# A change to a kernel

A Trainium2 kernel in raw Bass. Each change is traced through the code before it is run; then its result is given, and at the end why.

## The inputs

From the reference program:

~~~python
D_MODEL = 1024
BATCH = 1
SEQ = 256
DEPTH = 2
N_MIXERS = 2
N_ATTN_LAYERS = (DEPTH + 1) // 2
N_MLSTM_LAYERS = DEPTH // 2
DA_HEADS = 8
DA_HEAD_DIM = 64
DA_V_DIM = 2 * DA_HEAD_DIM
DA_PROJ = 3 * DA_HEADS * 2 * DA_HEAD_DIM
Q_BLOCK = 128
REL_BUCKETS = 32
REL_MAX_DIST = 128
ML_HEADS = 4
ML_V_DIM = D_MODEL // ML_HEADS
ML_QK_DIM = ML_V_DIM // 2
ML_CHUNK = 64
CONV_WIDTH = 4
ML_QK_WIDTH = 2 * ML_HEADS * ML_QK_DIM
ML_V_WIDTH = ML_HEADS * ML_V_DIM
ML_PROJ = ML_QK_WIDTH + 2 * ML_V_WIDTH + 2 * ML_HEADS
D_FF = 4 * D_MODEL
EPS = 1e-6
DEPTH_2 = 1
PLE_DIM = 256
RET_HEADS = 4
RET_QK_DIM = 256
RET_V_DIM = 512
RET_CHUNK = 128
MLA_HEADS = 8
MLA_NOPE_DIM = 128
MLA_ROPE_DIM = 64
MLA_QK_DIM = MLA_NOPE_DIM + MLA_ROPE_DIM
MLA_V_DIM = 128
MLA_Q_LORA = 384
MLA_KV_LORA = 256
ATTN_BLOCK = 128
D_FF_2 = 4 * D_MODEL
ROPE_BASE = 10000.0
RMS_EPS = 1e-6
RET_QK_W = RET_HEADS * RET_QK_DIM
RET_V_W = RET_HEADS * RET_V_DIM
MLA_V_W = MLA_HEADS * MLA_V_DIM
def setup_inputs(seed=0):
    out = dict(first_inputs(seed))
    for name, value in second_inputs(seed + 1).items():
        if name != "x":
            out[name + "_2"] = value
    return out
def setup_inputs(seed=0):
    import zlib
    import numpy as np
    out = dict(_drawn_inputs(seed))
    spreads = {}
    factors = {'mlstm_b_i': 64.0,
     'mlstm_conv_b': 8.0,
     'mlstm_head_norm': 2.814,
     'ret_norm_2': 10.796,
     'q_lat_norm_2': 8.0,
     'kv_lat_norm_2': 4.75,
     'q_norm_2': 8.0,
     'k_norm_2': 8.0,
     'norm_ple_2': 146.935,
     'norm_mlp_2': 3.539}
    for name, (base, spread) in spreads.items():
        noise = np.random.default_rng([zlib.crc32(name.encode()), seed]).standard_normal(out[name].shape)
        drawn = base * np.exp(spread * noise) if base else spread * noise
        out[name] = __import__('jax').numpy.asarray(drawn.astype(out[name].dtype))
    for name, factor in factors.items():
        out[name] = (out[name] * factor).astype(out[name].dtype)
    return out
~~~

## The kernel

This version passes the check below. Parts that the changes do not touch are left out, as marked.

~~~python
import math
from contextlib import ExitStack
import numpy as np
import concourse.bass as bass
from concourse import mybir
F32 = mybir.dt.float32
F32R = mybir.dt.float32r
BF16 = mybir.dt.bfloat16
I32 = mybir.dt.int32
ALU = mybir.AluOpType
ACT = mybir.ActivationFunctionType
AXIS = mybir.AxisListType.X
P = 128
S = 256
TT = S // P
D = 1024
DC = D // P
FF = 4 * D
HALF = 512
EPS = 1e-6
NEG = -1e30
UNIT = 1024
RING = 8
AHEAD = 6
AHEAD_0 = AHEAD - 1
DA_H, DA_D = 8, 64
ML_H, ML_QK, ML_V = 4, 128, 256
CONV = 4
RET_H, RET_QK, RET_V = 4, 256, 512
MLA_H, NOPE, ROPE = 8, 128, 64
MLA_QK = NOPE + ROPE
Q_LORA, KV_LORA = 384, 256
# ... lines 33 to 40 left out
GAIN = {}
for _name, _rows in GAIN_ROWS:
    GAIN[_name] = sum(r for n, r in GAIN_ROWS[:len(GAIN)])
assert sum(r for _, r in GAIN_ROWS) == P
# ... lines 45 to 72 left out
def schedule(w):
    groups, stream = {}, []
    count = [0]
    def group(name, weight, col, ncols, source, nchunks, act, dve, rows=0, per=2, last=None):
        groups[name] = dict(index=len(groups), units=[], ncols=ncols, source=source, act=act, dve=dve,
                            weight=weight, col=col, nchunks=nchunks, rows=rows, per=per)
        if weight is not None:
            chunks(name, 0, nchunks if last is None else last)
    def chunks(name, first, last):
        g, c = groups[name], first
        while c < last:
            n = min(g["per"], last - c)
            src = g["weight"][g["rows"] + c * P:g["rows"] + (c + n) * P, g["col"]:g["col"] + g["ncols"]]
            g["units"].append((count[0], c, n))
            stream.append(("unit", count[0], src.rearrange("(c p) n -> p c n", p=P), n, g["ncols"]))
            count[0] += 1
            c += n
    def swap_pairs():
        group(f"none{len(groups)}", None, 0, 0, None, 0, 0, 0)
# ... lines 92 to 97 left out
    for name, col in (("q0", 0), ("k0", D), ("q1", HALF), ("k1", D + HALF), ("v0", 2 * D), ("v1", 2 * D + HALF)):
        group(name, qkv, col, HALF, "x0", DC, 2, 0)
    for n in range(2):
        group(f"ao{n}", w["attn_w_out"], n * HALF, HALF, "oT", DC, 0, 0, last=0)
# ... lines 102 to 106 left out
    group("gate", ml, 3 * D, 2 * ML_H, "x2", DC, 2, 0, per=8, last=0)
    group("mq", ml, 0, HALF, "x2", DC, 2, 0, last=DC - 2)
    chunks("gate", 0, DC)
    chunks("mq", DC - 2, DC)
    for name, col in (("mk", HALF), ("mv0", D), ("mv1", D + HALF), ("mo0", 2 * D), ("mo1", 2 * D + HALF)):
        group(name, ml, col, HALF, "x2", DC, 2, 0)
    for n in range(2):
        group(f"mw{n}", w["mlstm_w_out"], n * HALF, HALF, "yT", DC, 0, 0, last=DC // 2)
# ... lines 115 to 119 left out
    at = np.cumsum([0, D, D, 2 * D, 2 * D, Q_LORA, KV_LORA + ROPE, D, D]).tolist()
    group("cq", win, at[4], Q_LORA, "x5", DC, 2, 0, last=DC // 2)
    group("ckv", win, at[5], KV_LORA + ROPE, "x5", DC, 2, 0, last=DC // 2)
    for name in ("cq", "ckv"):
        chunks(name, DC // 2, DC)
    for name, col in (("rq0", at[0]), ("rq1", at[0] + HALF), ("rk0", at[1]), ("rk1", at[1] + HALF)):
        group(name, win, col, HALF, "x5", DC, 2, 0)
    for n in range(3):
        group(f"uq{n}", w["w_uq_2"], n * HALF, HALF, "latq", Q_LORA // P, 2, 0)
    for n in range(4):
        group(f"ukv{n}", w["w_ukv_2"], n * HALF, HALF, "latkv", KV_LORA // P, 2, 0)
    for n in range(4):
        group(f"rv{n}", win, at[2] + n * HALF, HALF, "x5", DC, 2, 0)
        if n:
            group(f"ret{n - 1}", None, 0, HALF, None, 0, 2, 2)
    group("rg0", win, at[3], HALF, "x5", DC, 2, 0)
    group("ret3", None, 0, HALF, None, 0, 2, 2)
    for n in range(1, 4):
        group(f"rg{n}", win, at[3] + n * HALF, HALF, "x5", DC, 2, 0)
    for name, col in (("gm0", at[7]), ("gm1", at[7] + HALF), ("gr0", at[6]), ("gr1", at[6] + HALF)):
        group(name, win, col, HALF, "x5", DC, 2, 0)
    for n in range(2):
        group(f"br{n}", w["w_br_2"], n * HALF, HALF, "roT", 2 * DC, 0, 2)
    for n in range(2):
        group(f"bm{n}", w["w_bm_2"], n * HALF, HALF, "moT", DC, 0, 2)
    for n in range(2):
        group(f"wo{n}", w["w_o_2"], n * HALF, HALF, "mixT", DC, 0, 0, last=DC // 2 if n == 0 else 2)
    for n in range(2):
        chunks(f"wo{n}", DC // 2 if n == 0 else 2, DC)
    mlp(2, w["w_up_2"], w["w_down_2"])
    assert groups["ao1"]["index"] % 2 and groups["mw1"]["index"] % 2 and groups["wo1"]["index"] % 2
# ... lines 151 to 157 stand in the diff
        act, dve = act + g["act"], dve + g["dve"]
        g["act_end"], g["dve_end"] = act, dve
        by_index.append(g)
    return groups, by_index, stream, mlps
def turns():
    order = [("gains0", 1, 0)]
    def split(name, chunks, c=0):
        for n in chunks:
            order.append((f"{name}.{c}", n, n))
# ... lines 167 to 203 left out
    split("x7", pairs)
    table, act, dve = {}, 0, 0
    for i, (name, a, d) in enumerate(order):
        table[name] = dict(index=i, act=act, dve=dve, act_end=act + a, dve_end=dve + d)
        act, dve = act + a, dve + d
    by_index = [table[name] for name, _, _ in order]
# ... lines 210 to 218 left out
def build(nc, w, out):
    groups, group_list, stream, mlps = schedule(w)
    turn, turn_list = turns()
    total_units = stream[-1][1] + 1
    NX = 8
    with ExitStack() as ctx:
        def sb(name, shape, dt=F32, scope=ctx):
            return scope.enter_context(nc.sbuf_tensor(name, [P, *shape], dt))
        def sem(name):
            return ctx.enter_context(nc.semaphore(name))
        x = sb("x", [TT, D])
        with ExitStack() as ph:
            raw = sb("raw", [RING, UNIT], scope=ph)
        w_lo = sb("w_lo", [RING, UNIT], F32R)
        w_hi = sb("w_hi", [RING, UNIT], F32R)
        a_both = sb("a_both", [DC, 2, S], F32R)
        a_hi, a_lo = (a_both[:, :, i, :] for i in range(2))
# ... lines 236 to 244 left out
        rstd = sb("rstd", [NX, TT])
# ... lines 246 to 288 left out
        with ExitStack() as ph:
# ... lines 290 to 299 left out
            gate = sb("gate", [TT, D], scope=ph)
# ... lines 301 to 376 left out
        score = ctx.enter_context(nc.psum_tensor("score", [P, 2, HALF], F32))
        down = [pair[1], score]
        ups = [pair[0], turn_ps]
        landed = [sem(f"landed{i}") for i in range(RING)]
        hi_ready = sem("hi_ready")
        lo_ready = sem("lo_ready")
        unit_used = sem("unit_used")
        group_act = sem("group_act")
# ... lines 385 to 461 left out
        l_norm = sem("l_norm")
        lq_ready = sem("lq_ready")
        lk_ready = sem("lk_ready")
        l_scored = sem("l_scored")
        l_masked = sem("l_masked")
        l_maxed = sem("l_maxed")
        l_exped = sem("l_exped")
        l_reced = sem("l_reced")
        gated = sem("gated")
# ... lines 471 to 478 stand in the diff
                ins.then_inc(step, 1)
                count[0] += 1
                return count[0]
            def wait(n=None):
                eng.wait_ge(step, count[0] if n is None else n)
            return mark, wait
        def gain_source(name):
            flat = w[name].rearrange("a b -> (a b)") if len(w[name].shape) == 2 else \
                w[name].rearrange("a b c -> (a b c)")
# ... lines 488 to 491 left out
        def wait_group(eng, name):
            eng.wait_ge(unit_used, groups[name]["units"][-1][0] + 1)
        def group_ps(name):
            return pair[groups[name]["index"] % 2]
# ... lines 496 to 499 left out
        OPERAND = {"x0": (a_hi, a_lo, 0), "x2": (a_hi, a_lo, 0), "x5": (a_hi, a_lo, 0), "x7": (a_hi, a_lo, 0),
                   "oT": (o_hi, o_lo, 0), "yT": (y_hi, y_lo, 0), "latq": (lat_hi, lat_lo, 0),
                   "latkv": (lat_hi, lat_lo, Q_LORA // P), "roT": (b_hi, b_lo, 0), "moT": (a_hi, a_lo, 0),
                   "mixT": (b_hi, b_lo, 0), "pT": (p_hi, p_lo, 0)}
        SPLIT = {"x0": (a_hi, a_lo, "attn_norm", 0), "x1": (a_hi, a_lo, "mlp_norm", 0),
                 "x2": (a_hi, a_lo, "mlstm_norm", 0), "x3": (a_hi, a_lo, "mlp_norm", DC),
                 "x5": (a_hi, a_lo, "norm_mix_2", 0), "x6": (a_hi, a_lo, "norm_mlp_2", 0),
                 "x7": (a_hi, a_lo, "norm_ple_2", 0), "oT": (o_hi, o_lo, "attn_subln", None),
                 "yT": (y_hi, y_lo, "mlstm_head_norm", 0),
                 "lat": (lat_hi, lat_lo, "q_lat_norm_2", 0), "roT": (b_hi, b_lo, "ret_norm_2", 0),
                 "moT": (a_hi, a_lo, None, 0), "mixT": (b_hi, b_lo, None, 0), "pT": (p_hi, p_lo, None, 0)}
        def split_parts(name):
            base, c0 = name.split(".")
            hi, lo, g, at = SPLIT[base]
            c0 = int(c0)
            n = turn[name]["act_end"] - turn[name]["act"]
            for j in range(n):
                c = c0 + j
                scale = None if g is None else gain(g, 0 if at is None else at + c)
                yield turn_bank(name)[:, j * S:(j + 1) * S], hi[:, c, :], lo[:, c, :], scale
        def run_group(name, each, slots=None, part=slice(None)):
            for n, unit in list(enumerate(groups[name]["units"]))[part]:
                each(unit)
                if slots and n in slots:
                    slots[n]()
        def ao_units(dense, slots):
            for (n, u), slot in zip(AO_UNITS, slots):
                dense(f"ao{n}", slot and {u: slot}, slice(u, u + 1))
        def x_version(v, nblocks=4):
            return 4 * (v - 1) + nblocks
        block = ctx.enter_context(nc.Block())
        @block.sync
        def _(sp):
            def load_x(n):
                cols = slice(n * HALF, (n + 1) * HALF)
                src = w["x"][0, :, cols].rearrange("(t p) n -> p t n", p=P)
                sp.dma_start(x[:, :, cols], src).then_inc(x_loaded[n], 16)
            load_x(0)
            def load(k, src, chunks, ncols, it=None):
                if it is not None or k >= RING:
                    used = k - RING + 1
                    sp.wait_ge(unit_used, used if it is None else it * RING + used)
                dst = raw[:, k % RING, 0:chunks * ncols].rearrange("p (c n) -> p c n", n=ncols)
                sp.dma_start(dst, src).then_inc(landed[k % RING], 16)
            def load_up(w1, k, i, it=None):
                cols = slice(i * HALF, (i + 1) * HALF) if it is None else bass.ds(it * HALF, HALF)
                rows = w1.rearrange("(c p) n -> p c n", p=P)
                for u in range(4):
                    load(k + u, rows[:, 2 * u:2 * u + 2, cols], 2, HALF, it)
            def load_down(w2, k, i, it=None):
                for u in range(4):
                    at = i * HALF + u * P if it is None else it * HALF + (u * P - HALF)
                    src = w2[at:at + P, :] if it is None else w2[bass.ds(at, P), :]
                    load(k + u, src.rearrange("p (c n) -> p c n", c=1), 1, D, it)
            def load_small():
                for name, rows in GAIN_ROWS[1:]:
                    at = GAIN[name]
                    sp.dma_start(gain_rows[at:at + rows, :], gain_source(name)).then_inc(gains_loaded, 16)
                sp.dma_start(square[:, 1:5, :], w["c_square"][:, 1:5, :]).then_inc(squares_loaded, 16)
            for item in stream:
                if item[0] == "unit":
                    _, k, src, chunks, ncols = item
                    load(k, src, chunks, ncols)
                    if k == 0:
                        load_x(1)
                    if k == RING - 1:
                        load_small()
                else:
                    _, k, w1, w2, _ = item
                    load_up(w1, k, 0)
                    with sp.Fori(1, FF // HALF) as i:
# ... lines 571 to 582 stand in the diff
            next_turn = [0]
            def product(o, hi, lo, whi, wlo, start, stop):
                pe.matmul(o, hi, whi, start=start, stop=False)
                pe.matmul(o, hi, wlo, start=False, stop=False)
                return pe.matmul(o, lo, whi, start=False, stop=stop)
            def wait_source(source, c):
                name, j = turn_of(source, c)
                value = turn[name]["dve"] + j + 1
                if value > seen["source"]:
                    pe.wait_ge(turn_dve, value)
                    seen["source"] = value
            def open_turn(name):
                assert turn[name]["index"] == next_turn[0], name
                next_turn[0] += 1
                if turn[name]["index"] >= 2:
                    before = turn_list[turn[name]["index"] - 2]
                    if before["act_end"] > before["act"]:
                        pe.wait_ge(turn_act, before["act_end"])
# ... lines 601 to 603 left out
            def transposed(name, sources, by=ident):
                bank = open_turn(name)
                for j, src in enumerate(sources):
                    last = pe.transpose(bank[:, j * P:(j + 1) * P], src, by)
                last.then_inc(turn_filled, 1)
            def chunks_of(tile, c0, n):
                return [tile[:, tt, c * P:(c + 1) * P] for c in range(c0, c0 + n) for tt in range(TT)]
# ... lines 611 to 618 left out
            def open_pair(name):
                i = groups[name]["index"]
                if i >= 2:
                    before = group_list[i - 2]
                    if before["act"]:
                        pe.wait_ge(group_act, before["act_end"])
                    if before["dve"]:
                        pe.wait_ge(group_dve, before["dve_end"])
                return group_ps(name)
            def dense(name, slots=None, part=slice(None)):
                g = groups[name]
                ps = group_ps(name) if part.start else open_pair(name)
                hi, lo, c_at = OPERAND[g["source"]]
                ncols, last_c = g["ncols"], g["units"][-1][1] + g["units"][-1][2] - 1
                def unit(u):
                    k, c0, n = u
                    wait_source(g["source"], c0 + n - 1)
                    pe.wait_ge(lo_ready, k + 1)
                    for tt in range(TT):
                        for j in range(n):
                            c = c0 + j
                            cols = slice(j * ncols, (j + 1) * ncols)
                            rows = slice(tt * P, (tt + 1) * P)
                            last = product(ps[:, tt, 0:ncols], hi[:, c_at + c, rows], lo[:, c_at + c, rows],
                                           w_hi[:, k % RING, cols], w_lo[:, k % RING, cols], c == 0, c == last_c)
                    last.then_inc(unit_used, 1)
                run_group(name, unit, slots, part)
            def mlp(m, source, slots, last_slot, last_split=None):
# ... lines 647 to 649 left out
                def at(value, it, per):
                    return value if it is None else it * per + value
                def up_unit(k, u, pairs):
                    slot = (k + u) % RING
                    for j in range(2):
                        c = 2 * u + j
                        for i in pairs:
                            for b in range(2):
                                at_col = j * HALF + (2 * i + b) * P
                                cols = slice(at_col, at_col + P)
                                pe.matmul(ups[i][:, b, :], w_hi[:, slot, cols], a_both[:, c, :, :],
                                          start=c == 0, stop=False)
                                last = pe.matmul(ups[i][:, b, S:], w_lo[:, slot, cols], a_hi[:, c, :],
                                                 start=False, stop=c == DC - 1)
                    return last
                def up(k, h, it):
                    for u in range(4):
                        pe.wait_ge(lo_ready, at(k + u + 1, it, RING))
                        if u == 0:
                            pe.wait_ge(up_summed, at(h, it, 2))
                        up_unit(k, u, range(2)).then_inc(unit_used, 1)
                def up_first(k):
                    for u in range(4):
                        wait_source(source, 2 * u + 1)
                        pe.wait_ge(lo_ready, k + u + 1)
# ... lines 675 to 683 left out
                def down_last(k, h):
                    pe.wait_ge(lo_ready, k + 4)
                    for n in range(2):
                        cols = slice(n * HALF, (n + 1) * HALF)
                        for tt in range(TT):
                            rows = slice(tt * P, (tt + 1) * P)
                            for u in range(4):
                                slot = (k + u) % RING
                                if n == 0 and tt == 0 and u % 2 == 0:
                                    pe.wait_ge(hid_lo, h + u // 2 + 1)
                                last = product(down[n][:, tt, :], e_hi[:, u, rows], e_lo[:, u, rows],
                                               w_hi[:, slot, cols], w_lo[:, slot, cols], False, u == 3)
# ... lines 696 to 701 left out
                def down_step(k, h, it=None):
                    pe.wait_ge(hid_lo, at(h + TT, it, TT))
                    for u in range(4):
                        pe.wait_ge(lo_ready, at(k + u + 1, it, RING))
                        for tt in range(TT):
                            rows = slice(tt * P, (tt + 1) * P)
                            for n in range(2):
                                cols = slice(n * HALF, (n + 1) * HALF)
                                slot = (k + u) % RING
                                last = product(down[n][:, tt, :], h_hi[:, u, rows], h_lo[:, u, rows],
                                               w_hi[:, slot, cols], w_lo[:, slot, cols], False, False)
# ... lines 713 to 721 left out
            def warm(n):
                for _ in range(n):
                    pe.matmul(score[:, 0, :], zeros[:, 0:P], zeros[:, :], start=True, stop=True)
# ... lines 725 to 746 left out
            def qk_turns(name, n):
                if n == 0:
                    pe.wait_ge(flip_loaded, 16)
                pe.wait_ge(group_act, groups[name]["act_end"])
# ... lines 751 to 754 left out
            def da_score(h):
# ... lines 756 to 760 left out
                pe.wait_ge(turn_act, turn["k0b" if h < 4 else "k1b"]["act_end"])
                for m in range(2):
                    rows = slice(DA_D * m, DA_D * (m + 1))
# ... lines 764 to 769 left out
            def da_value(h):
                bank = open_turn(f"av{h}")
                pe.wait_ge(turn_act, turn[f"ap{h}"]["act_end"])
                pe.wait_ge(group_act, groups[f"v{h // 4}"]["act_end"])
# ... lines 774 to 801 left out
            def cumulate():
# ... lines 803 to 806 left out
                pe.matmul(score[:, 0, ML_H:2 * ML_H], triu, g_lf[:, 1, :], start=False, stop=True).then_inc(ml_cum, 1)
# ... lines 808 to 812 left out
            def conv_turn(b):
                pe.wait_ge(group_act, groups["mq" if b < 2 else "mk"]["act_end"])
                c0 = 2 * (b % 2)
                transposed(f"conv{b}", [ml_qk[:, b // 2, tt, c * P:(c + 1) * P]
                                        for c in (c0, c0 + 1) for tt in range(TT)])
            def ml_score(h):
# ... lines 819 to 825 left out
                pe.matmul(score[:, h % 2, TALL], k[:, P:S], q[:, P:S], start=True, stop=True).then_inc(ml_scored, 1)
            def ml_value(h):
                pe.wait_ge(ml_weighted, h + 1)
                pe.wait_ge(ml_ones, 1)
                pe.wait_ge(group_act, groups["mv1"]["act_end"])
# ... lines 831 to 838 left out
            dense("gate")
# ... lines 840 to 855 left out
            def lat_turn(c, n):
                pe.wait_ge(group_act, groups["ckv"]["act_end"])
# ... lines 858 to 862 left out
            def ret_score(h):
# ... lines 864 to 866 left out
                for j in range(2):
                    c = 2 * h + j
                    pe.matmul(score[:, h % 2, WIDE], rk_t[:, c, 0:P], rq_t[:, c, :], start=j == 0, stop=j == 1)
                for j in range(2):
                    c = 2 * h + j
                    last = pe.matmul(score[:, h % 2, TALL], rk_t[:, c, P:S], rq_t[:, c, P:S],
                                     start=j == 0, stop=j == 1)
                last.then_inc(ret_scored, 1)
            def ret_value(h):
                ps = open_pair(f"ret{h}")
                pe.wait_ge(ret_decayed, h + 1)
                pe.wait_ge(group_act, groups[f"rv{h}"]["act_end"])
                v = work[:, h % 2, :, :]
                pe.matmul(ps[:, 0, :], ret_s[:, h, 0:P], v[:, 0, :], start=True, stop=True)
                pe.matmul(ps[:, 1, :], ret_s[:, h, P:S], v[:, 0, :], start=True, stop=False)
                pe.matmul(ps[:, 1, :], ret_s[:, h, TALL], v[:, 1, :], start=False, stop=True).then_inc(ret_out, 1)
            def mla_turn(which, part, b):
                tile, ready = (lq_sb, lq_ready) if which == "mq" else (kv, lk_ready)
                pe.wait_ge(ready, 1 if (which, part) == ("mk", "n") else 2)
                if part == "n":
                    src = [tile[:, tt, 2 * b + j, 0:NOPE] for j in range(2) for tt in range(TT)]
                else:
                    src = [rot[:, tt, 4 * b + 2 * j:4 * b + 2 * j + 2, :] for j in range(2) for tt in range(TT)]
                transposed(f"{which}{part}{b}", src)
            def mla_score(h):
# ... lines 892 to 895 left out
                pe.wait_ge(turn_act, turn["mkn3"]["act_end"])
                pe.wait_ge(turn_dve, turn["mkr1"]["dve_end"])
                rows = slice(ROPE * (h % 2), ROPE * (h % 2 + 1))
                for cols, q, k in ((WIDE, slice(P, S), slice(0, S)), (TALL, slice(0, P), slice(0, P))):
                    o = score[:, h % 2, cols]
                    pe.matmul(o, lq_n[:, h, q], lk_n[:, h, k], start=True, stop=False)
                    last = pe.matmul(o, lq_t[rows, h // 2, q], lk_t[rows, h // 2, k], start=False, stop=True)
# ... lines 903 to 906 left out
            def mla_value(h):
                bank = open_turn(f"lv{h}")
                pe.wait_ge(turn_act, turn[f"lp{h}"]["act_end"])
# ... lines 910 to 960 left out
            def mo_turn(c):
                pe.wait_ge(turn_act, turn["lv7"]["act_end"])
# ... lines 963 to 971 left out
            dense("wo1", None, slice(0, 1))
            dense("wo0", None, second)
            dense("wo1", {2: lambda: (x_turn(6, 0), x_turn(6, 2))}, slice(1, 4))
            def p_turn():
                pe.wait_ge(p_loaded, 16 * TT)
                transposed("pT.0", chunks_of(p_sb, 0, 2))
            mlp(2, "x6", {0: lambda: (x_turn(6, 4), x_turn(6, 6)), 1: p_turn},
                lambda: (x_turn(7, 0), x_turn(7, 2)), "pT.0")
            for n in range(2):
# ... lines 981 to 987 stand in the diff
            sizes = {item[1]: item[3] * item[4] for item in stream if item[0] == "unit"}
            split_to = [0]
            junk_free = [None]
            def square_sum(src, total, cols, done, value):
                if junk_free[0]:
                    act.wait_ge(*junk_free[0])
                junk_free[0] = (done, value)
                act.activation(junk[:, cols], src, ACT.Square, accum_out=total).then_inc(done, 1)
            def split_unit(k, it=None):
                if it is not None or k >= RING:
                    used = k - RING + 1
                    act.wait_ge(unit_used, used if it is None else it * RING + used)
                land = 16 * (k // RING + 1)
                act.wait_ge(landed[k % RING], land if it is None else it * 16 + land)
                n = sizes.get(k, UNIT) if it is None else UNIT
                act.activation(w_hi[:, k % RING, 0:n], raw[:, k % RING, 0:n], ACT.Copy).then_inc(hi_ready, 1)
# ... lines 1004 to 1007 left out
            def split_turn(name):
                wait_turn(act, name)
                for src, hi, _, scale in split_parts(name):
                    if scale is None:
                        act.activation(hi, src, ACT.Copy).then_inc(turn_act, 1)
                    else:
                        act.activation(hi, src, ACT.Copy, scale=scale).then_inc(turn_act, 1)
# ... lines 1015 to 1026 left out
            def dense(name, slots=None, part=slice(None), ahead=AHEAD):
                run_group(name, lambda u: split_until(u[0] + ahead), slots, part)
            def empty(name, outs, func=ACT.Copy, scales=None):
                wait_group(act, name)
                for tt in range(TT):
                    ps = group_ps(name)[:, tt, 0:groups[name]["ncols"]]
                    ps = ps if len(outs[tt].shape) == 2 else ps.rearrange("p (a b) -> p a b", a=outs[tt].shape[1])
                    if scales is None:
                        act.activation(outs[tt], ps, func).then_inc(group_act, 1)
                    else:
                        act.activation(outs[tt], ps, func, scale=scales[tt]).then_inc(group_act, 1)
            def row_norm(v):
                return [rstd[:, v, tt:tt + 1] for tt in range(TT)]
            def mlp(m, meanwhile=None):
                k0, steps = mlps[m], FF // HALF
                h0 = m * steps * TT
                def at(value, it, per):
                    return value if it is None else it * per + value
                def step(k, h, it=None, hi=h_hi):
                    for i in range(2):
                        if it is None and k == k0 and i == 0:
                            act.wait_ge(up_half, m + 1)
                        else:
                            act.wait_ge(unit_used, at(k + 4, it, RING))
# ... lines 1051 to 1053 left out
                    if it is not None:
                        act.wait_ge(unit_used, at(k + 8, it, RING))
                    for i in range(2):
                        act.wait_ge(hid_ready, at(h + i + 1, it, TT))
# ... lines 1058 to 1069 left out
                step(k0 + 4 + RING * (steps - 2), h0 + TT * (steps - 1), hi=e_hi)
# ... lines 1071 to 1081 left out
            def setup_slot():
                wait_turn(act, "gains")
                act.activation(gains[:, DC:], turn_bank("gains")[:, DC:P], ACT.Copy).then_inc(turn_act, 1)
                act.wait_ge(turn_act, turn["gains"]["act_end"])
                act.wait_ge(lam_spread, 1)
                act.activation(lam_e[:, :], score[:, 1, 0:2], ACT.Exp).then_inc(lam_exp, 1)
# ... lines 1088 to 1090 left out
            def da_exp(h):
                act.wait_ge(da_maxed, h + 1)
                b = h % 2
                for j, cols in enumerate((WIDE, TALL)):
# ... lines 1095 to 1107 left out
            empty_qk = lambda name, n: empty(name, [qk_sb[:, n, tt, :] for tt in range(TT)], scales=row_norm(0))
# ... lines 1109 to 1161 left out
            def weights():
# ... lines 1163 to 1169 left out
                act.activation(g_em, g_nm, ACT.Exp, scale=-1.0).then_inc(ml_em, 1)
            def convolve(b):
                wait_turn(act, f"conv{b}")
                for j in range(2):
                    c = 2 * b + j
                    act.activation(ml_t[:, c, :], turn_bank(f"conv{b}")[:, j * S:(j + 1) * S], ACT.Identity,
                                   scale=gain("mlstm_conv_w", (CONV - 1) * DC + c), bias=gain("mlstm_conv_b", c))\
# ... lines 1177 to 1211 left out
            split_until(groups["cq"]["units"][0][0] + 3)
# ... lines 1213 to 1217 left out
            def empty_cq():
                act.wait_ge(rstd_ready, 6)
                empty("cq", [lat_sb[:, tt, 0:Q_LORA] for tt in range(TT)], scales=row_norm(5))
            dense("ckv", {2: empty_cq}, second, AHEAD - 1)
            empty("ckv", [lat_sb[:, tt, Q_LORA:] for tt in range(TT)], scales=row_norm(5))
            def lat_squares():
                act.wait_ge(group_act, groups["ckv"]["act_end"])
                for tt in range(TT):
                    for n, cols in enumerate((slice(0, Q_LORA), slice(Q_LORA, LAT))):
                        square_sum(lat_sb[:, tt, cols], lat_ss[:, n, tt:tt + 1], cols, lat_sq, 2 * tt + n + 1)
            def empty_rope(name):
# ... lines 1229 to 1231 left out
                empty(name, [work[:, 0, tt, :] for tt in range(TT)], scales=row_norm(5))
            def mla_copy(which, b):
# ... lines 1234 to 1236 left out
                act.activation(dst, turn_bank(name).rearrange("p (h s) -> p h s", h=2), ACT.Copy,
                               scale=gain("q_norm_2" if which == "mq" else "k_norm_2", 0)).then_inc(turn_act, 1)
            def ret_squares(h):
                act.wait_ge(ret_out, h + 1)
                ps = group_ps(f"ret{h}")
                for tt in range(TT):
                    square_sum(ps[:, tt, :], ret_ss[:, tt, h:h + 1], slice(0, HALF), group_act,
                               groups[f"ret{h}"]["act_end"] - 1 + tt)
            def mla_exp(h):
                act.wait_ge(l_maxed, h + 1)
                b = h % 2
                for j, cols in enumerate((WIDE, TALL)):
# ... lines 1249 to 1254 left out
            def mla_value(h):
                wait_turn(act, f"lv{h}")
                act.wait_ge(l_reced, h + 1)
                for tt in range(TT):
                    act.activation(lo_sb[:, tt, h * P:(h + 1) * P], turn_bank(f"lv{h}")[:, tt * P:(tt + 1) * P],
                                   ACT.Copy, scale=l_rec[:, h % 2, 1 - tt:2 - tt]).then_inc(turn_act, 1)
# ... lines 1261 to 1277 left out
            for n in range(3):
                dense(f"uq{n}")
                empty(f"uq{n}", [flat_q[:, tt * MLA_H * MLA_QK + n * HALF:tt * MLA_H * MLA_QK + (n + 1) * HALF]
                                 for tt in range(TT)], scales=[lat_r[:, 0, tt:tt + 1] for tt in range(TT)])
            for n in range(4):
                dense(f"ukv{n}")
                empty(f"ukv{n}", [kv[:, tt, 2 * n:2 * n + 2, :] for tt in range(TT)],
                      scales=[lat_r[:, 1, tt:tt + 1] for tt in range(TT)])
            def empty_value(n):
# ... lines 1287 to 1292 left out
                empty(f"rv{n}", [work[:, n % 2, tt, :] for tt in range(TT)], scales=row_norm(5))
            def empty_gate(n):
# ... lines 1295 to 1297 left out
                empty(f"rg{n}", [work[:, n % 2, tt, :] for tt in range(TT)], ACT.Silu, row_norm(5))
# ... lines 1299 to 1319 left out
            empty("gm0", [gm[:, tt, 0:HALF] for tt in range(TT)], ACT.Sigmoid, row_norm(5))
            dense("gm1", {n: (lambda n=n: split_turn(f"roT.{8 + 2 * n}")) for n in range(4)})
            empty("gm1", [gm[:, tt, HALF:D] for tt in range(TT)], ACT.Sigmoid, row_norm(5))
            dense("gr0")
            empty("gr0", [gr[:, tt, 0:HALF] for tt in range(TT)], ACT.Sigmoid, row_norm(5))
            dense("gr1")
            empty("gr1", [gr[:, tt, HALF:D] for tt in range(TT)], ACT.Sigmoid, row_norm(5))
# ... lines 1327 to 1338 left out
            split_until(groups["pl0"]["units"][0][0] + 3)
            split_turn("x7.0")
            split_turn("x7.2")
            for n in range(2):
                cols = slice(n * HALF, (n + 1) * HALF)
                dense(f"pl{n}", ahead=AHEAD - 2 + n)
                empty(f"pl{n}", [ple[:, tt, cols] for tt in range(TT)])
            for n in range(2):
                cols = slice(n * HALF, (n + 1) * HALF)
# ... lines 1348 to 1356 stand in the diff
            sizes = {item[1]: item[3] * item[4] for item in stream if item[0] == "unit"}
            split_to = [0]
            def split_unit(k, it=None):
                dve.wait_ge(hi_ready, k + 1 if it is None else it * RING + (k + 1))
                n = sizes.get(k, UNIT) if it is None else UNIT
                dve.tensor_tensor(w_lo[:, k % RING, 0:n], raw[:, k % RING, 0:n], w_hi[:, k % RING, 0:n],
                                  ALU.subtract).then_inc(lo_ready, 1)
            def split_until(k):
                while split_to[0] <= min(k, total_units - 1):
                    split_unit(split_to[0])
                    split_to[0] += 1
            def dense(name, slots=None, part=slice(None), ahead=AHEAD):
                run_group(name, lambda u: split_until(u[0] + ahead), slots, part)
            def split_turn(name):
                dve.wait_ge(turn_act, turn[name]["act_end"])
                for src, hi, lo, scale in split_parts(name):
                    if scale is None:
                        dve.tensor_tensor(lo, src, hi, ALU.subtract).then_inc(turn_dve, 1)
                    else:
                        dve.scalar_tensor_tensor(lo, src, scale, hi.bitcast(F32), ALU.mult, ALU.subtract)\
                            .then_inc(turn_dve, 1)
            def copy_turn(name, dst, src):
                if turn[name]["act_end"] > turn[name]["act"]:
                    dve.wait_ge(turn_act, turn[name]["act_end"])
                else:
                    wait_turn(dve, name)
                dve.tensor_copy(dst, src).then_inc(turn_dve, 1)
# ... lines 1384 to 1387 left out
            def mlp(m, v, meanwhile=None):
                k0, steps = mlps[m], FF // HALF
                h0 = m * steps * TT
                def at(value, it, per):
                    return value if it is None else it * per + value
                def step(k, h, it=None, hi=h_hi, lo=h_lo):
                    for i in range(2):
                        dve.wait_ge(up_copied, at(h + i + 1, it, TT))
# ... lines 1396 to 1398 left out
                    for i in range(2):
                        dve.wait_ge(up_summed, at(h + i + 1, it, TT))
# ... lines 1401 to 1405 left out
                    for i in range(2):
                        dve.wait_ge(hid_hi, at(h + i + 1, it, TT))
                        rows = slice(2 * i, 2 * i + 2)
                        dve.tensor_tensor(lo[:, rows, :], hid[:, rows, :], hi[:, rows, :], ALU.subtract)\
# ... lines 1410 to 1421 left out
                step(k0 + 4 + RING * (steps - 2), h0 + TT * (steps - 1), hi=e_hi, lo=e_lo)
# ... lines 1423 to 1440 left out
            def add_to_x(name, n):
                wait_group(dve, name)
                cols = slice(n * HALF, (n + 1) * HALF)
                for tt in range(TT):
                    dve.tensor_tensor(x[:, tt, cols], x[:, tt, cols], group_ps(name)[:, tt, :], ALU.add)\
# ... lines 1446 to 1461 left out
            def bias_slot():
                dve.wait_ge(bias_psum, 1)
                dve.tensor_copy(bias_rows[0:DA_H, :], score[0:DA_H, 0, 0:3 * P - 1]).then_inc(bias_rows_ready, 1)
# ... lines 1465 to 1469 left out
            def setup_slot():
                dve.wait_ge(fgain_t_loaded, 16)
                dve.wait_ge(turn_act, turn["gains"]["act_end"])
# ... lines 1473 to 1493 left out
            def reduced_angles():
                for part in (PI_A, PI_B, PI_C):
                    own()
                    mark(dve.scalar_tensor_tensor(a_flat, k_flat, -part, a_flat, ALU.mult, ALU.add))
# ... lines 1498 to 1522 left out
            def da_mix(h):
# ... lines 1524 to 1527 left out
                for j, cols in enumerate((WIDE, TALL)):
                    own(scaled[j])
                    last = dve.scalar_tensor_tensor(da_p[:, h, cols], da_e[:, b, 0, cols],
# ... lines 1531 to 1575 left out
            def ml_gates():
                dve.wait_ge(group_act, groups["gate"]["act_end"])
# ... lines 1578 to 1584 left out
            def ml_log_forget():
                dve.wait_ge(ml_ln, 1)
                last = None
                for tt in range(TT):
                    last = dve.scalar_tensor_tensor(g_lf[:, tt, :], g_fz[:, tt, :], 0.0, g_ln[:, tt, :],
# ... lines 1590 to 1626 left out
            def convolve(b):
                name = f"conv{b}"
                dve.wait_ge(turn_act, turn[name]["act_end"])
                done = [0, 0]
                for shift in range(1, CONV):
                    for j in range(2):
                        c = 2 * b + j
                        tap = gain("mlstm_conv_w", (CONV - 1 - shift) * DC + c)
                        src = turn_bank(name)[:, j * S:(j + 1) * S - shift]
# ... lines 1636 to 1648 left out
            def ml_denominators(half):
                two = slice(2 * half, 2 * half + 2)
                dve.wait_ge(turn_act, turn[f"mv{2 * half + 1}.1"]["act_end"])
# ... lines 1652 to 1662 left out
            def ml_finish(half):
# ... lines 1664 to 1667 left out
                dve.wait_ge(group_act, groups[f"mo{half}"]["act_end"])
# ... lines 1669 to 1703 left out
            def shared_key():
                dve.wait_ge(group_act, groups["ckv"]["act_end"])
# ... lines 1706 to 1717 left out
            def ret_rotate(name):
                n = ("rq0", "rq1", "rk0", "rk1").index(name)
                dve.wait_ge(group_act, groups[name]["act_end"])
# ... lines 1721 to 1723 left out
                src, dst = (work[:, i, :, :].rearrange("p t (h d) -> p t h d", h=2) for i in range(2))
# ... lines 1725 to 1740 left out
            def ret_value(h):
                dve.wait_ge(group_act, groups[f"ret{h}"]["act_end"])
# ... lines 1743 to 1745 left out
            def gate_out(n):
                dve.wait_ge(ret_norm, 1)
                dve.wait_ge(group_act, groups[f"rg{n}"]["act_end"])
                dve.wait_ge(group_dve, groups["ret3"]["dve_end"])
                cols = slice(n * HALF, (n + 1) * HALF)
                for tt in range(TT):
                    last = dve.scalar_tensor_tensor(ret[:, tt, cols], ret[:, tt, cols], ret_r[:, tt, n:n + 1],
# ... lines 1753 to 1770 left out
            def mla_q(tt):
# ... lines 1772 to 1775 left out
                part = lq_sb[:, tt, :, NOPE:]
                mark(dve.tensor_tensor(part, part, spread_to(rope_gain[:, 0, :], 1, [MLA_H, ROPE]), ALU.mult))
# ... lines 1778 to 1780 left out
                rotate(rot[:, tt, :, 0:half], rot[:, tt, :, half:], prod[:, tt, :, 0:half], prod[:, tt, :, half:],
                       part[:, :, 0:half], part[:, :, half:], cos, sin).then_inc(lq_ready, 1)
            def mla_k():
                dve.wait_ge(l_norm, 2)
                for tt in range(TT):
                    k = kv[:, tt, :, 0:NOPE]
                    last = dve.tensor_tensor(k, k, spread_to(lk_r[:, tt, :], 2, [MLA_H, NOPE]), ALU.mult)
                last.then_inc(lk_ready, 1)
            def mla_k_rot():
                wait_turn(dve, "mqr1")
                for tt in range(TT):
                    last = dve.tensor_tensor(rot[:, tt, :, :], spread_to(kr_sb[:, 3, tt, :], 1, [MLA_H, ROPE]),
# ... lines 1793 to 1798 left out
            def mla_logits(h):
# ... lines 1800 to 1803 left out
                dve.tensor_tensor(l_e[:, b, :], score[:, b, 0:SCORE], mask[:, :], ALU.add).then_inc(l_masked, 1)
                dve.wait_ge(l_masked, h + 1)
                for j, cols in enumerate((WIDE, TALL)):
                    last = dve.tensor_reduce(l_nm[:, b, j:j + 1], l_e[:, b, cols], AXIS, ALU.max, negate=True)
                last.then_inc(l_maxed, 1)
            def mla_recip(h):
                dve.wait_ge(l_exped, h + 1)
                if h >= 2:
                    dve.wait_ge(turn_act, turn[f"lv{h - 2}"]["act_end"])
# ... lines 1813 to 1860 left out
            def mix_ret(n):
                wait_group(dve, f"br{n}")
                dve.wait_ge(group_act, groups["gr1"]["act_end"])
                cols = slice(n * HALF, (n + 1) * HALF)
                for tt in range(TT):
                    dve.tensor_tensor(mix[:, tt, cols], group_ps(f"br{n}")[:, tt, :], gr[:, tt, cols], ALU.mult)\
                        .then_inc(group_dve, 1)
            def mix_mla(n):
                wait_group(dve, f"bm{n}")
                cols = slice(n * HALF, (n + 1) * HALF)
                for tt in range(TT):
                    dve.tensor_tensor(gm[:, tt, cols], group_ps(f"bm{n}")[:, tt, :], gm[:, tt, cols], ALU.mult)\
                        .then_inc(group_dve, 1)
                for tt in range(TT):
                    dve.wait_ge(group_dve, groups[f"bm{n}"]["dve_end"] - 1 + tt)
# ... lines 1876 to 1888 left out
            add_to_x("wo0", 0)
            dense("wo1", {2: lambda: (split_turn("x6.0"), split_turn("x6.2"))}, slice(1, 4))
            add_to_x("wo1", 1)
            split_turn("x6.4")
            split_turn("x6.6")
            mlp(2, 6, lambda: split_turn("pT.0"))
            mlp_end(2, 6, "x7")
            dense("pl0", ahead=AHEAD - 2)
# ... lines 1897 to 1905 stand in the diff
                        .then_inc(out_ready, 1)
        @block.gpsimd
        def _(pool):
            mark, own = own_order(pool, pool_step)
            def factor(dst, means, sums, scale, eps, done):
                mark(pool.tensor_scalar(means, sums, scale, eps, ALU.mult, ALU.add))
                own()
                shape = dst.shape[1:]
# ... lines 1914 to 1917 left out
            def x_factor(v):
                pool.wait_ge(x_squared, TT * (v + 1 - (v > 4)))
                factor(rstd[:, v, :], msx[:, v, :], ssx[:, v, :], 1 / D, EPS, rstd_ready)
# ... lines 1921 to 1929 left out
            for i, name in enumerate(("attn_lambda_q1", "attn_lambda_k1", "attn_lambda_q2", "attn_lambda_k2")):
# ... lines 1931 to 1945 left out
            for n in range(DA_H // 2):
                pool.wait_ge(turn_act, turn[f"av{2 * n + 1}"]["act_end"])
# ... lines 1948 to 1975 left out
            factor(rstd[:, 4, :], msx[:, 4, :], ssx[:, 4, :], 1 / D, EPS, rstd_ready)
# ... lines 1977 to 1982 left out
            pool.tensor_tensor(rstd[:, 5, :], msx[:, 5, :], mhalf[:, 0:TT], ALU.pow).then_inc(rstd_ready, 1)
# ... lines 1984 to 1991 left out
            pool.wait_ge(group_act, groups["uq2"]["act_end"])
# ... lines 1993 to 1997 left out
            pool.wait_ge(group_act, groups["ukv3"]["act_end"])
# ... lines 1999 to 2006 left out
            pool.wait_ge(group_act, groups["ret3"]["act_end"])
# ... lines 2008 to 2013 left out
_INS = ["x", "rel_bias", "attn_norm", "attn_w_in", "attn_lambda_q1", "attn_lambda_k1", "attn_lambda_q2",
# ... lines 2015 to 2018 left out
        "w_down_2", "norm_ple_2", "w_ple_gate_2", "w_ple_2"]
_ONE_LAYER = ["attn_w_in", "attn_w_out", "mlstm_w_in", "mlstm_w_out", "w_in_2", "w_uq_2", "w_ukv_2", "w_br_2",
              "w_bm_2", "w_o_2", "w_up_2", "w_down_2", "w_ple_gate_2", "w_ple_2"]
# ... lines 2022 to 2035 left out
~~~

## The check

Each version is built for the chip and then run in the instruction-level simulator with its race detector on. The run must end, and the outputs must be finite and agree with the reference within bounds. A version can fail by a data race, a semaphore race, a deadlock, NaN or inf, wrong values, a read of memory that it has not written, or a refusal by the build. The simulator fills memory that was never written with NaN and refuses most reads of bytes that still belong to an earlier tile.

## Change 1, to the kernel above

~~~diff
--- before.py
+++ after.py
@@ -151,7 +151,7 @@
     for n in range(2):
         group(f"pl{n}", w["w_ple_2"], n * HALF, HALF, "pT", 2, 2, 0)
     for n in range(2):
-        group(f"pg{n}", w["w_ple_gate_2"], n * HALF, HALF, "x7", DC, 2, 0)
+        group(f"pg{n}", w["w_ple_gate_2"], n * HALF, HALF, "x7", DC, 2 + n, 0)
     act = dve = 0
     by_index = []
     for g in groups.values():
@@ -471,8 +471,10 @@
         mixed = sem("mixed")
         p_loaded = sem("p_loaded")
         out_ready = sem("out_ready")
+        tail_done = sem("tail_done")
         out_stored = sem("out_stored")
         bias_dram = nc.dram_tensor("bias_scratch", (DA_H, SCORE), F32, kind="Internal").ap()
+        TAIL = [(0, slice(0, HALF)), (1, slice(0, S)), (1, slice(S, HALF))]
         def own_order(eng, step):
             count = [0]
             def mark(ins):
@@ -571,12 +573,11 @@
                         load_up(w1, k - 4, None, i)
                         load_down(w2, k, None, i)
                     load_down(w2, k + 60, FF // HALF - 1)
-            for n in range(2):
-                for tt in range(TT):
-                    sp.wait_ge(out_ready, 2 * n + tt + 1)
-                    sp.dma_start(out[0, tt * P:(tt + 1) * P, n * HALF:(n + 1) * HALF],
-                                 gate[:, tt, n * HALF:(n + 1) * HALF]).then_inc(out_stored, 16)
-            sp.wait_ge(out_stored, 64)
+            parts = [(tt, 0, HALF) for tt in range(TT)] + [(tt, HALF + c.start, HALF + c.stop) for tt, c in TAIL]
+            for i, (tt, c0, c1) in enumerate(parts):
+                sp.wait_ge(out_ready, i + 1)
+                sp.dma_start(out[0, tt * P:(tt + 1) * P, c0:c1], gate[:, tt, c0:c1]).then_inc(out_stored, 16)
+            sp.wait_ge(out_stored, 16 * len(parts))
         @block.tensor
         def _(pe):
             seen = {"source": 0}
@@ -981,7 +982,19 @@
                 pe.wait_ge(x_ready, x_version(7, 2))
                 dense(f"pl{n}")
             dense("pg0", {0: lambda: (x_turn(7, 4), x_turn(7, 6))})
-            dense("pg1")
+            g = groups["pg1"]
+            ps = open_pair("pg1")
+            wait_source("x7", DC - 1)
+            for tt, cols in TAIL:
+                rows = slice(tt * P, (tt + 1) * P)
+                for k, c0, n in g["units"]:
+                    pe.wait_ge(lo_ready, k + 1)
+                    for j in range(n):
+                        c = c0 + j
+                        at = slice(j * HALF + cols.start, j * HALF + cols.stop)
+                        last = product(ps[:, tt, cols], a_hi[:, c, rows], a_lo[:, c, rows], w_hi[:, k % RING, at],
+                                       w_lo[:, k % RING, at], c == 0, c == DC - 1)
+                last.then_inc(tail_done, 1)
         @block.scalar
         def _(act):
             mark, own = own_order(act, act_step)
@@ -1348,9 +1361,13 @@
                 if n == 0:
                     dense("pg0", {0: lambda: (split_turn("x7.4"), split_turn("x7.6")), 2: lambda: x_squares(7)})
                     act.wait_ge(rstd_ready, 8)
+                    empty("pg0", [gate[:, tt, cols] for tt in range(TT)], ACT.Sigmoid, row_norm(7))
                 else:
                     dense("pg1")
-                empty(f"pg{n}", [gate[:, tt, cols] for tt in range(TT)], ACT.Sigmoid, row_norm(7))
+            for i, (tt, cols) in enumerate(TAIL):
+                act.wait_ge(tail_done, i + 1)
+                act.activation(gate[:, tt, HALF + cols.start:HALF + cols.stop], group_ps("pg1")[:, tt, cols],
+                               ACT.Sigmoid, scale=rstd[:, 7, tt:tt + 1]).then_inc(group_act, 1)
         @block.vector
         def _(dve):
             mark, own = own_order(dve, dve_step)
@@ -1897,9 +1914,10 @@
             dense("pl1", ahead=AHEAD - 1)
             for n in range(2):
                 dense(f"pg{n}", {0: lambda: (split_turn("x7.4"), split_turn("x7.6"))} if n == 0 else None)
-                dve.wait_ge(group_act, groups[f"pg{n}"]["act_end"])
-                cols = slice(n * HALF, (n + 1) * HALF)
-                for tt in range(TT):
+                parts = [(tt, slice(0, HALF)) for tt in range(TT)] if n == 0 else TAIL
+                for i, (tt, cols) in enumerate(parts):
+                    dve.wait_ge(group_act, groups[f"pg{n}"]["act_end"] - len(parts) + i + 1)
+                    cols = slice(n * HALF + cols.start, n * HALF + cols.stop)
                     mark(dve.tensor_tensor(gate[:, tt, cols], gate[:, tt, cols], ple[:, tt, cols], ALU.mult))
                     own()
                     dve.tensor_tensor(gate[:, tt, cols], gate[:, tt, cols], x[:, tt, cols], ALU.add)\
~~~

### Trace

1. The diff, hunk by hunk.
 - `schedule`: `pg1` declares `act = 2 + 1 = 3` where it was 2, so its `act_end` rises by one.
 - Semaphores: new `tail_done`, and new list `TAIL = [(0, 0:512), (1, 0:256), (1, 256:512)]`.
 - SP: output stores go from four to five; the final wait becomes `16 * len(parts)`.
 - PE: `dense("pg1")` is replaced by a part-outer loop over `pair[...]`, which increments `tail_done` three times and `unit_used` not at all.
 - ACT: `empty` now runs for `pg0` only; three sigmoids for `pg1` each wait on `tail_done`.
 - DVE: the final gate step waits per part on `group_act` and handles two parts, then three.

2. Counts on `group_act`. Let B be `pg1`'s starting count. ACT emits three activations, each `.then_inc(group_act, 1)`, giving B+1, B+2, B+3, and `act_end` is B+3. DVE waits for `act_end - 3 + i + 1`, which is B+1, B+2, B+3 for i = 0, 1, 2. For `pg0`, `act_end - 2 + i + 1` gives the first and second sigmoid. Only ACT increments this semaphore, and its queue is strict FIFO. Each value therefore names one activation.

3. Stores. `parts` on SP is (0, 0:512), (1, 0:512), (0, 512:1024), (1, 512:768), (1, 768:1024). DVE produces `out_ready` 1 to 5 in exactly that order, with columns `512 + cols.start` onward. SP waits for 1, 2, 3, 4, 5. The final total is 5 × 16 = 80, the value awaited. The five DMAs share `out_stored`, but only the full 80 is awaited, so early engine completions of another DMA cannot satisfy it.

4. Does dropping `unit_used` for `pg1` strand anyone? Its eight chunks at `per=2` make four units, the last four of the stream: T-4 to T-1, with T = `total_units`. The largest reuse wait is for k = T-1, with `used = T-1-8+1 = T-8`. Units 0 to T-9 satisfy it, and all of those precede `pg0`, whose units are T-8 to T-5. The old `wait_group(act, "pg1")` inside `empty` would have needed count T, but that call now covers only `pg0`. No printed waiter needs an increment from `pg1`.

5. Weight slots across the re-read. PE visits the four units three times instead of once. They occupy four distinct slots of eight, and no unit follows them, so nothing overwrites `w_hi` or `w_lo`. On trip one PE waits for `lo_ready >= k+1` for each; trips two and three find those satisfied. ACT's and DVE's `dense("pg1")` still run `split_until`, capped at T-1, and neither depends on `tail_done` before its splits finish. No cycle appears here.

6. Product shapes. Part 0 uses `at = j*512 : j*512+512`, output `ps[:, 0, 0:512]`: one 2 KiB bank. Part 1 uses `at = j*512 : j*512+256`, output `ps[:, 1, 0:256]`. Part 2 uses `at = j*512+256 : j*512+512`, output `ps[:, 1, 256:512]`. With `n = 2`, j*512+512 reaches 1024, the size of `UNIT`. Left operands are `a_hi[:, c, rows]`, 128 columns. `wait_source("x7", DC - 1)` covers every chunk before the first matmul.

7. Accumulation flags. Part 1 starts at c = 0 and stops at c = 7 before part 2 begins. Part 2's start clears the written-bits of the whole bank, columns 0:256 included. Does that spoil part 1? The Trainium skill's PSUM page says only bits are cleared, not data, and no matmul adds to columns 0:256 afterwards. The values would be right.

8. Who touches bank `ps[:, 1, :]` when? The pair is indexed `[:, tt, ...]` with 512 fp32 per `tt`, so parts 1 and 2 share one bank and all four partition quadrants. PE's order is:
 - last matmul of part 1, `last.then_inc(tail_done, 1)`, making the value 2;
 - immediately afterwards, part 2's first matmul into columns 256:512. Its only waits are `lo_ready` waits that were already met in step 5.
 
 ACT's second trip is `act.wait_ge(tail_done, 2)` and then an activation reading `group_ps("pg1")[:, 1, 0:256]`. ACT therefore reads the bank as soon as part 1 completes.

9. Is there any line that makes PE hold part 2 until ACT has finished? In the new loop PE waits on `lo_ready` only; `open_pair("pg1")` waits on the group two earlier, before the loop. ACT waits on `tail_done` at 2, not 3. Neither direction is ordered. Part 2 has 4 units × 2 chunks × 3 matmuls = 24 matmuls of 256 columns, while the ACT read of 256 columns starts on part 1's completion. The overlap is met unless ACT is late by that whole run. ACT has only `pg0`'s sigmoids and part 0's sigmoid ahead of it, and part 0's is released 24 matmuls earlier.

10. Do disjoint columns excuse it? The PSUM page says a TensorE write and a ScalarE read on the same bank and quadrant collide even at different addresses, and that the hardware does not arbitrate. Rows are all 128 partitions for both accesses, so no quadrant is spared. The suspicion stands as a PSUM bank conflict.

11. Part 0 against part 1: ACT reads bank `tt = 0` while PE writes bank `tt = 1`. Different banks, so this early release is clean. The third sigmoid waits for `tail_done` 3, after PE's last write. DVE reads only `gate`, `ple` and `x` in SBUF here.

12. Other new accesses. `rstd[:, 7, tt:tt+1]` is read after `act.wait_ge(rstd_ready, 8)` in the `n == 0` branch. ACT writes `gate` columns 512:1024 while DVE works on 0:512, and in the tail each part's columns are disjoint. DVE's `mark` and `own()` still separate its multiply from its add. One more semaphore is requested; the full count cannot be formed from the printed lines, but nothing suggests the limit is near.

13. Weighing. Semaphore counts, slots, stores and values all close. The one open fault is PE writing `ps[:, 1, 256:512]` while ACT reads `ps[:, 1, 0:256]` of the same bank, with no wait on either side. Its natural timing makes the overlap nearly certain. The numbers would probably still agree if only bytes were compared, so the remaining chance of a pass lies in a detector that ignores banks. The forecast is a race report of the bank-conflict kind.

Verdict before the run: it fails with a data race (chance of passing: 13 in 100).

### Result

The version failed with a data race.

~~~text
PsumBankConflict: PSUM bank conflict (core 0): Activation READ(pair1) and the earlier PE WRITE(pair1) both use PSUM bank 3, partitions 0-31, and nothing orders them: the earlier instruction is PE instruction #5588 and engine Activation is only synchronized with PE instructions through #5569.
Prior Instruction I-5174 :  PE Matmult wait:S[lo_ready]>=381 out=[dt.float32@pair1_set+768:[[1024, 128], [1, 256]]] in=[dt.float32r@w_hi_set+4352:[[8192, 128], [1, 256]], dt.float32r@a_both_set+3200:[[4096, 128], [1, 128]]] start_tensor_calc=False stop_tensor_calc=False tile_size=(128, 128) tile_position=(0, 0) 
Current Instruction I-6804 : ACT Activation wait:S[tail_done]>=2 out=[dt.float32@gate_set+1536:[[2048, 128], [1, 256]]] in=[dt.float32@pair1_set+512:[[1024, 128], [1, 256]], 0, dt.float32@rstd_set+15:[[16, 128], [1, 1]], 0] func=ActivationFunctionType.Sigmoid  update:S[group_act]++1
~~~

## Trying a fix

Steps 8 to 10 found this. `pair1_set+768` is part 2 at `ps[:, 1, 256:512]`; its PE #5588 lies past #5569, the last PE instruction that Activation's `tail_done>=2` covers, while Activation reads `pair1_set+512`. Part 2 needs another bank. `pg0`'s pair keeps the overlap, once its sigmoids are awaited.

~~~diff
--- before.py
+++ after.py
@@ -988,4 +988,7 @@
             for tt, cols in TAIL:
                 rows = slice(tt * P, (tt + 1) * P)
+                if cols.start:
+                    pe.wait_ge(group_act, groups["pg0"]["act_end"])
+                    ps = group_ps("pg0")
                 for k, c0, n in g["units"]:
                     pe.wait_ge(lo_ready, k + 1)
@@ -1367,5 +1370,6 @@
             for i, (tt, cols) in enumerate(TAIL):
                 act.wait_ge(tail_done, i + 1)
-                act.activation(gate[:, tt, HALF + cols.start:HALF + cols.stop], group_ps("pg1")[:, tt, cols],
+                ps = group_ps("pg0" if cols.start else "pg1")[:, tt, cols]
+                act.activation(gate[:, tt, HALF + cols.start:HALF + cols.stop], ps,
                                ACT.Sigmoid, scale=rstd[:, 7, tt:tt + 1]).then_inc(group_act, 1)
         @block.vector
~~~

Part 2 now writes and is read in the other pair, so the sigmoid of part 1 shares no bank with it. The wait for `pg0`'s `act_end` orders the older reads of that bank first, and `pg0`'s sigmoids need nothing from `pg1`'s products, so no cycle forms. `tail_done` at 3 still guards the last read. No memory or semaphore is added. What remains is a left-out user of `pair[0]` or a second fault hidden by the first. Chance of passing: 90 in 100.

The patched version passed the check.

The pass confirms that the bank conflict is gone and that no left-out use of `pair[0]` or second fault stopped the run; the patched version was not run on a chip. The patch cures the fault. All three parts and their early release stay. It gives up only some freedom: PE's part 2 now waits for `pg0`'s sigmoids, which ACT issues before any of `pg1`'s anyway. The printed tail shows no other place to mend.

## Why change 1 failed

The deciding rule is on the Trainium skill's PSUM page: two engines may not use one bank and quadrant at once, whatever the columns. Before the change, `empty("pg1")` began with `wait_group`, so ACT read only after the last unit. The page says that the hardware does not arbitrate and that colliding readers mostly get wrong data, so a chip would be harmed whenever the two overlap (not run).

The trace in hindsight. The forecast was right. Steps 8 to 10 decided it. Recounts agree: 24 matmuls per part, five stores giving 80, and `group_act` B+1 to B+3. Step 12's semaphore total and step 4's claim about other waiters rest partly on left-out lines; the build completed and the run reached the conflict, which settles the first. The patched version keeps ACT's `group_act` increments, the omitted `unit_used`, the five stores and the DVE waits. Its pass supports steps 2 to 5 in the simulator. It does not test step 7, because part 2 no longer shares a bank with part 1; that step rests on the PSUM page.

To carry over. When a PSUM result is released in pieces so another engine can start early, check that the producer's next piece lies in a different bank (or quadrant) from the piece being read, or that the producer waits for that read before it writes; disjoint columns of one bank are not enough.
